# A change to a kernel

A Trainium2 kernel in Tile. Each change is traced through the code before it is run; then its result is given, and at the end why.

## The inputs

From the reference program:

~~~python
D_MODEL = 2048
BATCH = 1
SEQ = 256
DEPTH = 1
CTX_LEN = 256
GRID_W = 64
Q_BLOCK = 128
ROPE_THETA = 10000.0
NORM_EPS = 1e-6
MLA_HEADS = 8
MLA_Q_LORA = 768
MLA_KV_LORA = 512
MLA_NOPE = 128
MLA_ROPE = 64
MLA_V = 128
GQA_HEADS = 8
GQA_KV_HEADS = 2
GQA_HEAD_DIM = 128
D_FF = 5632
CONV_W = 3
N_BRANCH = 2
KV_COLS = MLA_KV_LORA + MLA_ROPE + 2 * GQA_KV_HEADS * GQA_HEAD_DIM
Q_COLS = MLA_Q_LORA + GQA_HEADS * GQA_HEAD_DIM
GATE_COLS = N_BRANCH * D_MODEL
IN_COLS = KV_COLS + Q_COLS + GATE_COLS
KV_SPLITS = [MLA_KV_LORA, MLA_KV_LORA + MLA_ROPE, MLA_KV_LORA + MLA_ROPE + GQA_KV_HEADS * GQA_HEAD_DIM]
kernel_name = "hybrid_mla_gqa_convffn_dit_prefix"
_drawn_inputs = setup_inputs
def setup_inputs(seed: int = 0) -> dict:
    key = jax.random.key(seed)
    ks = jax.random.split(key, 24)
    f32 = jnp.float32
    def nrm(k, shape, scale):
        return jax.random.normal(k, shape, f32) * scale
    def gain(k, shape):
        return 1.0 + 0.01 * jax.random.normal(k, shape, f32)
    L, D = DEPTH, D_MODEL
    return {
        "x": nrm(ks[0], (BATCH, SEQ, D), 1.0),
        "c": nrm(ks[1], (BATCH, D), 1.0),
        "ctx": nrm(ks[2], (BATCH, CTX_LEN, D), 1.0),
        "c_ctx": nrm(ks[3], (D,), 0.5),
        "w_ada": nrm(ks[4], (L, D, 6 * D), 0.5 * D ** -0.5),
        "b_ada": nrm(ks[5], (L, 6 * D), 0.01),
        "norm1_g": gain(ks[6], (L, D)),
        "w_in": nrm(ks[7], (L, D, IN_COLS), D ** -0.5),
        "mla_q_norm_g": gain(ks[8], (L, MLA_Q_LORA)),
        "w_q_up": nrm(ks[9], (L, MLA_Q_LORA, MLA_HEADS * (MLA_NOPE + MLA_ROPE)), MLA_Q_LORA ** -0.5),
        "mla_kv_norm_g": gain(ks[10], (L, MLA_KV_LORA)),
        "w_kv_up": nrm(ks[11], (L, MLA_KV_LORA, MLA_HEADS * (MLA_NOPE + MLA_V)), MLA_KV_LORA ** -0.5),
        "gqa_q_norm_g": gain(ks[12], (L, GQA_HEAD_DIM)),
        "gqa_k_norm_g": gain(ks[13], (L, GQA_HEAD_DIM)),
        "w_br_a": nrm(ks[14], (L, MLA_HEADS * MLA_V, D), (MLA_HEADS * MLA_V) ** -0.5),
        "w_br_b": nrm(ks[15], (L, GQA_HEADS * GQA_HEAD_DIM, D), (GQA_HEADS * GQA_HEAD_DIM) ** -0.5),
        "w_out": nrm(ks[16], (L, D, D), D ** -0.5),
        "norm2_g": gain(ks[17], (L, D)),
        "w_up": nrm(ks[18], (L, D, 2 * D_FF), D ** -0.5),
        "conv_w": nrm(ks[19], (L, CONV_W, 2 * D_FF), CONV_W ** -0.5),
        "conv_b": nrm(ks[20], (L, 2 * D_FF), 0.01),
        "w_down": nrm(ks[21], (L, D_FF, D), D_FF ** -0.5),
        "final_norm_g": gain(ks[22], (D,)),
    }
def setup_inputs(seed=0):
    import zlib
    import numpy as np
    out = dict(_drawn_inputs(seed))
    spreads = {}
    factors = {'ctx': 4.397,
     'c_ctx': 3.467,
     'b_ada': 6.384,
     'norm1_g': 8.0,
     'mla_q_norm_g': 8.0,
     'w_q_up': 4.285,
     'mla_kv_norm_g': 8.0,
     'gqa_q_norm_g': 8.0,
     'gqa_k_norm_g': 8.0,
     'norm2_g': 8.0,
     'conv_b': 8.0,
     'final_norm_g': 5.664}
    for name, (base, spread) in spreads.items():
        noise = np.random.default_rng([zlib.crc32(name.encode()), seed]).standard_normal(out[name].shape)
        drawn = base * np.exp(spread * noise) if base else spread * noise
        out[name] = __import__('jax').numpy.asarray(drawn.astype(out[name].dtype))
    for name, factor in factors.items():
        out[name] = (out[name] * factor).astype(out[name].dtype)
    return out
~~~

## The kernel

This version passes the check below. Parts that the changes do not touch are left out, as marked.

~~~python
from contextlib import ExitStack
import numpy as np
import concourse.bass as bass
import concourse.tile as tile
from concourse import mybir
from concourse.masks import make_identity
F32 = mybir.dt.float32
F32R = mybir.dt.float32r
AF = mybir.ActivationFunctionType
ALU = mybir.AluOpType
AX = mybir.AxisListType
ENG = mybir.EngineType
P = 128
D = 2048
KT = D // P
T = 256
NTOK = 512
CQ0, QB0, GA0 = 1088, 1856, 2880
FF = 5632
FT = FF // P
H = 8
EPS = 1e-6
TAIL = 3
CHUNKS = (2, 3, 3, 4, 4)
def free(ap):
    n = 1
    for s in ap.shape[1:]:
        n *= s
    return n
class Pace:
    def __init__(self):
        self.pe = 0.0
        self.left = {"dve": 0.0, "act": 0.0, "dma": 0.0}
        self.lanes = []
        self.busy = False
    def tensor(self, us):
        self.pe += us
        for k in self.left:
            self.left[k] = max(0.0, self.left[k] - us)
    def add(self, gen, after=0.0, limit=2.0, dma=1e9, prio=1):
        lane = [gen, self.pe + after, limit, dma, prio]
        self.lanes.append(lane)
        self.lanes.sort(key=lambda x: x[4])
        return gen
    def limit(self, gen, limit):
        for lane in self.lanes:
            if lane[0] is gen:
                lane[2] = limit
# ... lines 49 to 63 left out
    def step(self, lane):
        d = next(lane[0], None)
        if d is None:
            self.lanes.remove(lane)
        else:
            lane[1] = self.pe + d
        return True
    def run(self, gen):
        for _ in gen:
            self.tick()
    def finish(self, *gens):
        gens = list(gens)
        self.lanes = [x for x in self.lanes if not any(x[0] is g for g in gens)]
        while gens:
            gens = [g for g in gens if next(g, None) is not None]
    def settle(self, keep=()):
        for lane in list(self.lanes):
            if not any(lane[0] is k for k in keep):
                self.finish(lane[0])
class Engine:
    def __init__(self, eng, pace, key):
        self.eng, self.pace, self.key = eng, pace, key
# ... lines 86 to 101 left out
def build(tc, a):
    with ExitStack() as es:
        es.enter_context(tc.manual_schedule(engines={ENG.PE}))
        _build(tc, tc.nc, es, a)
def _build(tc, nc, es, a):
    pace = Pace()
    PE, POOL = nc.tensor, nc.gpsimd
    ACT, DVE = Engine(nc.scalar, pace, "act"), Engine(nc.vector, pace, "dve")
    run, finish = pace.run, pace.finish
    big = es.enter_context(tc.tile_pool(name="big", bufs=1))
    ring = es.enter_context(tc.tile_pool(name="ring", bufs=4))
    units = es.enter_context(tc.tile_pool(name="units", bufs=3))
    cst = es.enter_context(tc.tile_pool(name="cst", bufs=1))
    tmp = es.enter_context(tc.tile_pool(name="tmp", bufs=3))
    psum = es.enter_context(tc.tile_pool(name="psum", bufs=8, space=bass.MemoryType.PSUM))
    def bank():
        return psum.tile([P, 512], F32, tag="bank", name="bank")
    def slot(tag, shape, dt=F32):
        return big.tile(shape, dt, tag=tag, name=f"s{tag}")
    def small(n, tag="st", bufs=8):
        return tmp.tile([P, n], F32, tag=tag, name=tag, bufs=bufs)
    def scratch(shape, dt=F32):
        return tmp.tile(shape, dt, tag="P", name="scratch", bufs=4)
    def load(src, shape):
        r = ring.tile(shape, F32, tag="raw", name="raw")
        nc.sync.dma_start(r, src)
        pace.left["dma"] += free(r) * P * 4 / 357e3
        return r
    def hi_lo(hi, lo, src):
        ACT.copy(hi, src)
        DVE.tensor_sub(lo, src, hi.bitcast(F32))
    def split(src, shape):
        h = units.tile(shape, F32R, tag="hi", name="hi")
        l = units.tile(shape, F32R, tag="lo", name="lo")
        hi_lo(h, l, src)
        return h, l
    ready = []
    def prepare(n):
        while len(ready) < n:
            u = next(stream, None)
            if u is None:
                break
            ready.append(u)
    def take(ahead=None):
        prepare(1 + (AHEAD if ahead is None else ahead))
        return ready.pop(0)
    def mm(out, lhsT, rhs, start, stop):
        n = free(rhs)
        pace.tensor(n * 0.417e-3 if rhs.dtype == F32R else max(n, 256) * 1.67e-3)
        PE.matmul(out, lhsT, rhs, start=start, stop=stop, skip_group_check=True)
    def mm3(out, lh, ll, rh, rl, first, last):
        mm(out, lh, rh, first, False)
        mm(out, lh, rl, False, False)
        mm(out, ll, rh, False, last)
    def transpose(out, src, n=P):
        pace.tensor(0.11)
        PE.transpose(out, src, ident[:n, :n])
    def flat(ap):
        return ap.rearrange("p a b -> p (a b)")
    mhalf = cst.tile([P, 16], F32, name="mhalf")
    DVE.memset(mhalf, -0.5)
    warm = cst.tile([P, 1], F32, name="warm")
    ACT.activation(warm, mhalf[:, 0:1], AF.Exp)
    ident = cst.tile([P, P], F32, name="ident")
    make_identity(nc, ident)
    ones = cst.tile([P, P], F32, name="ones")
    POOL.memset(ones, 1.0)
    cs = cst.tile([P, 16, 32], F32, name="cs")
    POOL.memset(cs, 0.0)
    def rstd(out, sums, n, cnt, extra=None):
        m = small(8)
        DVE.tensor_scalar(out=m[:, :n], in0=sums, scalar1=1.0 / cnt, scalar2=EPS, op0=ALU.mult, op1=ALU.add)
        POOL.tensor_tensor(out=out, in0=m[:, :n], in1=mhalf[:, :n], op=ALU.pow)
        if extra is not None:
            DVE.tensor_scalar(out=out, in0=out, scalar1=extra, scalar2=None, op0=ALU.mult)
    xin = [slot(g, [P, D]) for g in ("ZC0", "K2", "G2", "G3")]
    def load_tokens(cnd):
        src = a["ctx"][0] if cnd else a["x"][0]
        for t in range(2):
            nc.sync.dma_start(xin[2 * cnd + t], src[t * P:(t + 1) * P, :])
    load_tokens(0)
    craw = tmp.tile([P, 2, 16], F32, tag="craw", bufs=1, name="craw")
    nc.sync.dma_start(craw[:, 0, :], a["c"][0].rearrange("(p j) -> p j", j=16))
    nc.sync.dma_start(craw[:, 1, :], a["c_ctx"].rearrange("(p j) -> p j", j=16))
    def silu_c():
        ex = tmp.tile([P, 2, 16], F32, tag="cex", bufs=1, name="cex")
        ACT.activation(ex, craw, AF.Exp, scale=-1.0)
        DVE.tensor_scalar(out=ex, in0=ex, scalar1=1.0, scalar2=None, op0=ALU.add)
        DVE.reciprocal(ex, ex)
        DVE.tensor_mul(cs.rearrange("p j c -> p c j")[:, 0:2, :], craw, ex)
    rows = slot("ZC1", [P, P])
    vec = cst.tile([P, 5, P], F32, name="vec")
# ... lines 194 to 203 left out
    def turn_vectors(i, n, src):
        ps = bank()
        for j in range(n):
            transpose(ps[:, j * P:(j + 1) * P], src[:, j * P:(j + 1) * P])
        DVE.tensor_copy(vec[:, i:i + n, :], ps[:, :n * P].rearrange("p (a b) -> p a b", b=P))
# ... lines 209 to 212 left out
    tabA = cst.tile([P, 2, 2, 64], F32, name="tabA")
# ... lines 214 to 239 left out
    def norm_tokens(cnd):
        rb = cst.tile([P, T], F32, name=f"rb{cnd}") if False else scratch([P, T])
        rr = []
        def spread(t, ss):
            r = small(1)
            rstd(r, ss, 1, D)
            rt = tmp.tile([P, P], F32, tag="rr", name="rr", bufs=2)
            DVE.tensor_copy(rt, r.broadcast_to([P, P]))
            rr.append(rt)
        for t in range(2):
# ... lines 250 to 253 left out
            else:
                s4 = small(4)
                for i in range(4):
                    ACT.activation(scratch([P, 512]), xin[2 + t][:, i * 512:(i + 1) * 512], AF.Square,
                                   accum_out=s4[:, i:i + 1])
                    yield 0.0
                DVE.reduce_sum(ss, s4, axis=AX.X)
            spread(t, ss)
        def turn(k2):
            ps = bank()
            for k in range(2):
                for t in range(2):
                    transpose(ps[:, (2 * k + t) * P:(2 * k + t + 1) * P],
                              xin[2 * cnd + t][:, (k2 + k) * P:(k2 + k + 1) * P])
            return k2, ps
        def scale(k2, ps):
            DVE.tensor_mul(xn[k2 // 4][:, k2 % 4:k2 % 4 + 2, cnd * T:(cnd + 1) * T],
                           ps.rearrange("p (k t) -> p k t", t=T), rb[:, None, :].broadcast_to([P, 2, T]))
# ... lines 272 to 292 left out
    def gemv_chunk(ci):
# ... lines 294 to 296 left out
        ps = bank()
        for j0 in range(0, 16, jn):
# ... lines 299 to 307 left out
            yield
        sb = scratch([P, 512])
        ACT.copy(sb[:, :cols], ps[:, :cols])
        tp = bank().rearrange("p (k c) -> p k c", c=P)
        for k in range(nk):
            transpose(tp[:, k, :], sb[:, k * P:(k + 1) * P])
        md = tmp.tile([P, 2, 4, 2], F32, tag="md", bufs=3, name="md")
# ... lines 315 to 338 left out
    s2col = cst.tile([P, KT], F32, name="s2col")
    a2col = cst.tile([P, KT], F32, name="a2col")
    gb = {}
    ada_done = set()
    def ada_rest():
        for vname, v, gslot in (("sh2", 3, None), ("sc2", 4, None), ("g2", 5, "K1")):
            for sec in range(2):
# ... lines 346 to 348 left out
                acc = tmp.tile([P, 1024], F32, tag="acc", bufs=1, name="acc")
# ... lines 350 to 360 left out
                if gslot is None:
                    ps = bank()
                    for g in range(2):
                        mm(ps[32 * g:32 * g + 32, :], ones[:, 0:32], acc[:, g * 512:(g + 1) * 512], True, True)
                    sb = scratch([P, 512])
                    ACT.copy(sb[0:64, :], ps[0:64, :])
                    yield 1.5
# ... lines 368 to 378 left out
                else:
                    if sec == 0:
                        gb[vname] = slot(gslot, [P, D])
                    for g in range(2):
                        c = slice(g * 512, (g + 1) * 512)
                        br = tmp.tile([1, 512], F32, tag="P", name="br", bufs=4)
# ... lines 385 to 398 left out
    sel = cst.tile([P, 2, P], F32, name="sel")
# ... lines 400 to 402 left out
    def gate1_sums():
        sums = tmp.tile([P, 1024], F32, tag="acc", bufs=1, name="sums")
# ... lines 405 to 418 left out
    def gate1_rows():
        gb["g1"] = slot("K1", [P, D])
        for n in range(4):
            br = tmp.tile([1, 512], F32, tag="P", name="br", bufs=4)
            nc.sync.dma_start(br, a["b_ada"][0:1, 2 * D + n * 512:2 * D + (n + 1) * 512])
            ps = bank()
            mm(ps, sel[:, n % 2, :], gb["sums"][:, (n // 2) * 512:(n // 2 + 1) * 512], True, False)
            mm(ps, ones[0:1, :], br, False, True)
            ACT.copy(gb["g1"][:, n * 512:(n + 1) * 512], ps)
            yield 1.0
# ... lines 429 to 431 left out
    def evac(key, first, pairs):
        def steps():
            for dst, ps in pairs:
                if first:
                    ACT.copy(dst, ps)
                else:
                    DVE.tensor_add(dst, ps, dst)
                yield 0.0
        if key in evacs:
            finish(evacs[key])
        evacs[key] = pace.add(steps(), limit=LIM_EVAC, prio=0)
    def w_rows(kt0, kn, c0, cn):
        return w_in[kt0 * P:(kt0 + kn) * P, c0:c0 + cn].rearrange("(k p) c -> p k c", p=P)
    def group_T(ps, w, mov, first, last):
        wh, wl = w
        mh, ml = mov
        for n in range(wh.shape[1] // P):
            mm3(ps[n // 2][:, (n % 2) * T:(n % 2 + 1) * T], wh[:, n * P:(n + 1) * P], wl[:, n * P:(n + 1) * P],
                mh, ml, first and n % 2 == 0, last)
    def zk(zt, k):
        return zt[:, 0, k, :], zt[:, 1, k, :]
    def halves(nk):
        return [(k0, min(2, nk - k0)) for k0 in range(0, nk, 2)]
    def block_a(ci):
        kt0, nk, z = starts[ci], CHUNKS[ci], zs[ci]
        if ci == 0:
            acc["kv"] = [slot(f"K0{n}", [P, NTOK]) for n in range(4)]
            acc["pe"] = cst.tile([64, NTOK], F32, name="acc_pe")
        ps = [bank() for _ in range(5)]
# ... lines 461 to 474 left out
        ps = [bank() for _ in range(4)]
# ... lines 476 to 485 left out
    def block_c(ci):
        kt0, nk, z = starts[ci], CHUNKS[ci], zs[ci]
        if ci == 0:
            acc["cq"] = slot("K1", [P, 6, T])
        ps = [bank() for _ in range(3)]
        for kk in range(nk):
            group_T(ps, take(), zk(z[0], kk), kk == 0, kk == nk - 1)
            yield
        evac("c", ci == 0, [(flat(acc["cq"][:, 2 * n:2 * n + 2, :]), ps[n]) for n in range(3)])
# ... lines 495 to 498 left out
        ps = [bank() for _ in range(4)]
# ... lines 500 to 511 left out
    def gview(i, n):
        return flat(gates[i][:, 2 * n:2 * n + 2, :])
    def block_g(cis, g):
        if cis[0] == 0:
            gates[g] = slot(f"G{g}", [P, 8, T])
        ps = [bank() for _ in range(4)]
        ks = [(ci, k) for ci in cis for k in range(CHUNKS[ci])]
        for i, (ci, k) in enumerate(ks):
            group_T(ps, take(), zk(zs[ci][0], k), i == 0, i == len(ks) - 1)
            yield
        evac(f"g{g}", cis[0] == 0, [(gview(g, n), ps[n]) for n in range(4)])
    def order(ci):
        if ci == nch - 1:
            return "bdca"
        o = ORDER0 if ci == 0 else ORDERM
        return "".join(x for x in o if x in "abcd") if ci == nch - 2 else o
    def rows2(w, nk, c0, cn, kt0=0):
        for k0, kn in halves(nk):
            r = load(w[(kt0 + k0) * P:(kt0 + k0 + kn) * P, c0:c0 + cn].rearrange("(k p) c -> p k c", p=P), [P, kn, cn])
            for k in range(kn):
                yield split(r[:, k, :], [P, cn])
    def weights():
        def wb(ci):
            r = load(w_rows(starts[ci], CHUNKS[ci], 576, 512), [P, CHUNKS[ci], 512])
            for k0, kn in halves(CHUNKS[ci]):
                yield split(r[:, k0:k0 + kn, :], [P, kn, 512])
        def win(ci, c0, cn):
            return rows2(w_in, CHUNKS[ci], c0, cn, starts[ci])
# ... lines 540 to 570 left out
    def lane_next(ci, gap):
        for _ in gemv_chunk(ci):
            yield gap
        for cnd in range(2):
            yield from make_z(ci, cnd)
    with tc.manual_schedule(engines={ENG.DVE, ENG.Activation}):
        g0 = gemv_chunk(0)
        for i, _ in enumerate(norm_tokens(0)):
            if i == 3:
                next(g0)
        turn_vectors(0, 1, rows)
        for _ in g0:
            pass
        for _ in make_z(0, 0):
            pass
    def lane_ctx():
        yield from norm_tokens(1)
        yield from make_z(0, 1)
    for ci in range(nch - 1):
        nxt = lane_next(ci + 1, (GAP0, GAP1, GAP2, GAP3)[ci])
        lc = None
        if ci > 0:
            pace.add(nxt, limit=NXT_LIM)
        if ci == REST_CI:
            pace.add(rest, after=REST_AFTER, limit=REST_LIM, dma=REST_DMA, prio=9)
        if ci == 2:
            pace.add(lane_tables(), after=5.0, limit=1.0, prio=8)
        for i, b in enumerate(order(ci)):
            if ci == 0 and i == CTX_AT:
                load_tokens(1)
                lc = pace.add(lane_ctx(), after=CTX_AFTER, limit=CTX_LIM, prio=0)
                pace.add(nxt, limit=NXT_LIM0)
            if lc is not None and b in "ab":
                finish(lc)
                lc = None
            run(block_g([ci], int(b)) if b in "0123" else {"a": block_a, "b": block_b, "c": block_c, "d": block_d}[b](ci))
        finish(nxt)
    last = nch - 1
    zo, zl_ = f"ZL{nch % 2}", f"ZL{last % 2}"
    run(block_b(last))
    run(block_d(last))
    pace.settle([rest])
    def rope(dst, src, cc, ssn, heads, q, tA, tB):
        d = 4 * q
        DVE.tensor_mul(tA.rearrange("p (h d) -> p h d", d=d), src.rearrange("p (h d) -> p h d", d=d),
                       cc.unsqueeze(1).broadcast_to([P, heads, d]))
        sv = src.rearrange("p (h x y q) -> p h x y q", x=2, y=2, q=q)
        tv = tB.rearrange("p (h x y q) -> p h x y q", x=2, y=2, q=q)
        nv = ssn.rearrange("p (x y q) -> p x y q", x=2, y=2)
        for y in range(2):
            DVE.tensor_mul(tv[:, :, :, y, :], sv[:, :, :, 1 - y, :],
                           nv[:, :, y, :].unsqueeze(1).broadcast_to([P, heads, 2, q]))
        DVE.tensor_add(dst, tA, tB)
    ssq = cst.tile([P, 2, 8], F32, name="ssq")
    rq = cst.tile([P, 2, 8], F32, name="rq")
    B = {}
    def head_squares(src, out):
        junk = tmp.tile([P, P], F32, tag="junk", bufs=2, name="junk")
        ACT.activation(junk, src, AF.Square, accum_out=out)
    def prep_b():
        kb, qb = acc["b"], acc["qb"]
        vb = slot("X3", [P, 2, 4, 2 * P], F32R)
        v_raw, kn = kb[:, :, 256:512], kb[:, :, 0:256]
        ssk, rk = small(8), small(8)
        for t in range(4):
            for h in range(2):
                head_squares(kn[:, t, h * P:(h + 1) * P], ssk[:, 2 * t + h:2 * t + h + 1])
            yield 0.0
        rstd(rk, ssk, 8, P)
        for t in range(2):
            for h in range(H):
                head_squares(qb[:, t, h * P:(h + 1) * P], ssq[:, t, h:h + 1])
                if h % 4 == 3:
                    yield 0.0
            rstd(rq[:, t, :], ssq[:, t, :], 8, P, float(P) ** -0.5)
        for t in range(4):
            k4 = kn[:, t, :].rearrange("p (h d) -> p h d", d=P)
            DVE.tensor_mul(k4, k4, rk[:, 2 * t:2 * t + 2].unsqueeze(2).broadcast_to([P, 2, P]))
            if t < 2:
                rt = scratch([P, 2, 256])
                rope(kn[:, t, :], kn[:, t, :], tabG[:, 1, 0, t, :], tabG[:, 1, 1, t, :], 2, 32, rt[:, 0, :], rt[:, 1, :])
            else:
                DVE.tensor_mul(k4, k4, gqk[:, 1, :].unsqueeze(1).broadcast_to([P, 2, P]))
            yield 0.0
        kbT = slot("X2", [P, 2, 2, NTOK], F32R)
        qbh = slot("X0", [P, 4, 512], F32R)
        qbl = slot("X1", [P, 4, 512], F32R)
        B.update(vb=vb, kT=kbT, qh=qbh, ql=qbl)
        def q_rope(t, h4):
            v = qb[:, t, h4 * 512:(h4 + 1) * 512]
            rope(v, v, tabG[:, 0, 0, t, :], tabG[:, 0, 1, t, :], 4, 32, scratch([P, 512]), scratch([P, 512]))
        def q_turn(h2):
            ps = bank()
            for h in range(2):
                for t in range(2):
                    transpose(ps[:, (2 * h + t) * P:(2 * h + t + 1) * P],
                              qb[:, t, (2 * h2 + h) * P:(2 * h2 + h + 1) * P])
            hi_lo(qbh[:, h2, :], qbl[:, h2, :], ps)
        q_rope(0, 0)
        yield 0.0
        for h in range(2):
            ps = bank()
            for t in range(4):
                transpose(ps[:, t * P:(t + 1) * P], kn[:, t, h * P:(h + 1) * P])
            hi_lo(kbT[:, 0, h, :], kbT[:, 1, h, :], ps)
            yield 0.0
        q_rope(1, 0)
        yield 0.0
        hi_lo(vb[:, 0], vb[:, 1], v_raw)
        yield 1.0
        q_turn(0)
        yield 0.0
        q_rope(0, 1)
        yield 0.0
        q_turn(1)
        yield 0.0
        q_rope(1, 1)
        yield 2.0
        q_turn(2)
        yield 0.0
        q_turn(3)
        yield 0.0
    exps = []
    def attn_head(passes, scale, v, oh, ol, ptag):
        pp = []
        for t in range(2):
            s = bank()
            ops = passes(t)
            for i, (l, r) in enumerate(ops):
                mm(s, l, r, i == 0, i == len(ops) - 1)
            mx, nb, sm, rc = small(1), small(1), small(1), small(1)
            DVE.reduce_max(mx, s, axis=AX.X)
            DVE.tensor_scalar(out=nb, in0=mx, scalar1=scale(t), scalar2=-1.0, op0=ALU.mult, op1=ALU.mult)
            p = scratch([P, NTOK])
            exps.append(ACT.activation(p, s, AF.Exp, bias=nb, scale=scale(t), accum_out=sm))
            DVE.reciprocal(rc, sm)
            ACT.activation(p, p, AF.Copy, scale=rc)
            pp.append(p)
            if t == 0:
                yield 0.0
        yield ATT1
        ptp = [bank(), bank()]
        for t in range(2):
            for kb in range(4):
                transpose(ptp[kb // 2][:, (kb % 2) * T + t * P:(kb % 2) * T + (t + 1) * P],
                          pp[t][:, kb * P:(kb + 1) * P])
        pt = slot(ptag, [P, 2, 4, T], F32R)
        for b in range(2):
            hi_lo(flat(pt[:, 0, 2 * b:2 * b + 2, :]), flat(pt[:, 1, 2 * b:2 * b + 2, :]), ptp[b])
        yield ATT2
        o = bank()
        for kb in range(4):
            vh, vl = v(kb)
            mm3(o[:, :T], vh, vl, pt[:, 0, kb, :], pt[:, 1, kb, :], kb == 0, kb == 3)
        ACT.copy(oh, o[:, :T])
        if ol is not None:
            DVE.tensor_sub(ol, o[:, :T], oh.bitcast(F32))
        yield 0.0
    def head_b(h):
        hk = h // 4
        if h == 0:
            B["o"] = slot("Y0", [P, H, T])
        ob = B["o"]
        kbT, qbh, qbl, vb = B["kT"], B["qh"], B["ql"], B["vb"]
        kh, kl = kbT[:, 0, hk, :], kbT[:, 1, hk, :]
        def passes(t):
            c = slice((h % 2) * T + t * P, (h % 2) * T + (t + 1) * P)
            qh, ql = qbh[:, h // 2, c], qbl[:, h // 2, c]
            return [(qh, kh), (qh, kl), (ql, kh)]
        return attn_head(passes, lambda t: rq[:, t, h:h + 1],
                         lambda kb: (vb[:, 0, kb, hk * P:(hk + 1) * P], vb[:, 1, kb, hk * P:(hk + 1) * P]),
                         ob[:, h, :], None, f"K{2 + h % 2}")
    rqa = cst.tile([P, 2], F32, name="rqa")
    kpp = cst.tile([P, 2, NTOK], F32R, name="kpp")
    A = {}
    def squares(blocks, out):
        ACT.activation(out, blocks[0], AF.Square)
        for b in blocks[1:]:
            s = scratch([P, NTOK])
            ACT.activation(s, b, AF.Square)
            DVE.tensor_add(out, out, s)
            yield 0.0
    def prep_cq():
        cq = acc["cq"]
        sq = scratch([P, NTOK])
        yield from squares([flat(cq[:, 2 * i:2 * i + 2, :]) for i in range(3)], sq)
        yield 2.0
        ps = bank()
        for t in range(2):
            for i in range(2):
                mm(ps[:, t:t + 1], sq[:, i * T + t * P:i * T + (t + 1) * P], ones[:, 0:1], t + i == 0, i == 1)
        rstd(rqa, ps[:, 0:2], 2, 768, float(192) ** -0.5)
        qh = slot("ZC0", [P, 6, T], F32R)
        ql = slot("ZC1", [P, 6, T], F32R)
        for n in range(6):
            ACT.activation(qh[:, n, :], cq[:, n, :], AF.Copy, scale=qng[:, n:n + 1])
            DVE.scalar_tensor_tensor(out=ql[:, n, :], in0=cq[:, n, :], scalar=qng[:, n:n + 1],
                                     in1=qh[:, n, :].bitcast(F32), op0=ALU.mult, op1=ALU.subtract)
            if n % 2:
                yield 0.0
        A["qh"], A["ql"] = qh, ql
    def prep_kpe():
        ps = bank().rearrange("p (t d) -> p t d", d=P)
        for t in range(4):
            transpose(ps[:, t, 0:64], acc["pe"][:, t * P:(t + 1) * P], 64)
        kr = tmp.tile([P, 4, 64], F32, tag="kr", bufs=1, name="kr")
        DVE.tensor_copy(kr, ps[:, :, 0:64])
        yield 0.0
        t1 = tmp.tile([P, 2, 64], F32, tag="kt1", bufs=1, name="kt1")
        for t in range(2):
            rope(kr[:, t, :], kr[:, t, :], tabA[:, 0, t, :], tabA[:, 1, t, :], 1, 16, t1[:, 0, :], t1[:, 1, :])
        yield 0.0
        ph, pl = scratch([P, 4, P]), scratch([P, 4, P])
        for i in range(2):
            DVE.tensor_copy(ph[:, :, 64 * i:64 * i + 64].bitcast(F32R), kr)
        POOL.memset(pl[:, :, 64:128], 0.0)
        DVE.tensor_sub(pl[:, :, 0:64], kr, ph[:, :, 0:64])
        yield 2.5
        for i, s in enumerate((ph, pl)):
            ps = bank()
            for t in range(4):
                transpose(ps[:, t * P:(t + 1) * P], s[:, t, :])
            ACT.copy(kpp[:, i, :], ps)
            yield 0.0
    def prep_ckv():
        kv = acc["kv"]
        sq = scratch([P, NTOK])
        yield from squares(kv, sq)
        yield 2.0
        ps = bank()
        for t in range(4):
            mm(ps[:, t:t + 1], sq[:, t * P:(t + 1) * P], ones[:, 0:1], t == 0, True)
        r = small(4)
        rstd(r, ps[:, 0:4], 4, 512)
        yield 1.8
        rbp = bank()
        for t in range(4):
            rr = tmp.tile([P, P], F32, tag="rr", name="rr", bufs=2)
            DVE.tensor_copy(rr, r[:, t:t + 1].broadcast_to([P, P]))
            mm(rbp[:, t * P:(t + 1) * P], rr, ident, t == 0, True)
        rb = scratch([P, NTOK])
        ACT.copy(rb, rbp)
        yield 0.5
        kh, kl = slot("K1", [P, 4, NTOK], F32R), []
        for n in range(4):
            y = scratch([P, NTOK])
            DVE.scalar_tensor_tensor(out=y, in0=kv[n], scalar=kvg[:, n:n + 1],
                                     in1=rb, op0=ALU.mult, op1=ALU.mult)
            kl.append(slot(f"K0{n}", [P, NTOK], F32R))
            hi_lo(kh[:, n, :], kl[n], y)
            yield 0.0
        A["kh"], A["kl"] = kh, kl
    def lane_heads_b(par):
        for h in range(par, H, 2):
            yield from head_b(h)
    def lane_latents():
        yield from prep_cq()
        yield from prep_ckv()
        yield from prep_kpe()
    pace.limit(rest, REST_LIM_B)
    lb = pace.add(prep_b(), limit=1.2)
    run(block_c(last))
    run(block_a(last))
    finish(evacs["a"], evacs["c"])
    lh = [lane_heads_b(i) for i in range(2)]
    ll = lane_latents()
    for g in range(4):
        run(block_g([last - 1, last], g))
        if g == 0:
            finish(lb)
            for i in range(2):
                pace.add(lh[i], after=4.0 * i, limit=LIM_ATT)
            pace.add(ll, limit=LIM_LAT, prio=3)
    finish(ll)
    def q_up(u):
        cqh, cql = A["qh"], A["ql"]
        ps = [bank() for _ in range(2)]
        pq = bank()
        for kt in range(6):
            wh, wl = take()
            for hh in range(4):
                c = slice(hh * 192, hh * 192 + P)
                mm3(ps[hh // 2][:, (hh % 2) * T:(hh % 2 + 1) * T], wh[:, c], wl[:, c], cqh[:, kt, :], cql[:, kt, :],
                    kt == 0 and hh % 2 == 0, kt == 5)
            vh = wh.rearrange("p (h c) -> p h c", c=192)[:, :, P:192]
            vl = wl.rearrange("p (h c) -> p h c", c=192)[:, :, P:192]
            for t in range(2):
                c = slice(t * P, (t + 1) * P)
                mm3(pq[:, t * T:(t + 1) * T], cqh[:, kt, c], cql[:, kt, c], vh, vl, kt == 0 and t == 0, kt == 5)
            yield
        A[u] = ps, pq
    def lane_q(u):
        ps, pq = A[u]
        if u == 0:
            A.update(nh=slot("X0", [P, 4, 512], F32R), nl=slot("X1", [P, 4, 512], F32R), qpk=slot("X2", [P, 2, H, P]),
                     p=slot("X3", [P, 4, 512], F32R))
        qpk, qp = A["qpk"], A["p"]
        for n in range(2):
            hi_lo(A["nh"][:, 2 * u + n, :], A["nl"][:, 2 * u + n, :], ps[n])
            yield 0.0
        tA, tB = scratch([P, 512]), scratch([P, 512])
        for t in range(2):
            c = slice(t * T, (t + 1) * T)
            rope(tA[:, c], pq[:, c], tabA[:, 0, t, :], tabA[:, 1, t, :], 4, 16, tA[:, c], tB[:, c])
            yield 0.0
        qv = tA.rearrange("p (t h d) -> p t h d", t=2, d=64)
        qk = qpk[:, :, 4 * u:4 * u + 4, :]
        for t in range(2):
            DVE.tensor_copy(qk[:, t, :, 0:64].bitcast(F32R), qv[:, t])
            DVE.tensor_sub(qk[:, t, :, 64:128], qv[:, t], qk[:, t, :, 0:64])
        yield 1.5
        for h2 in range(2 * u, 2 * u + 2):
            pt = bank()
            for h in range(2):
                for t in range(2):
                    transpose(pt[:, (2 * h + t) * P:(2 * h + t + 1) * P], qpk[:, t, 2 * h2 + h, :])
            ACT.copy(qp[:, h2, :], pt)
            yield 0.0
    pace.limit(rest, REST_LIM_Q)
    run(q_up(0))
    finish(*lh)
    lq = [pace.add(lane_q(0), limit=3.0, prio=0)]
    run(q_up(1))
    finish(lq[0])
    lq.append(pace.add(lane_q(1), limit=3.0, prio=0))
    def branch(oh, ol, done, before=None):
        for g in range(2):
            ps = [bank() for _ in range(4)]
            for h in range(H):
                if before is not None and h == 6 and g == 0:
                    before()
                group_T(ps, take(), (oh[:, h, :], ol[:, h, :]), h == 0, h == H - 1)
                yield
            def end(g=g, ps=ps):
                for n in range(4):
                    done(g, n, ps[n])
                    yield 0.0
            pace.add(end(), limit=LIM_EVAC, prio=0)
    obh = slot(zl_, [P, H, T], F32R)
    obl = slot(zo, [P, H, T], F32R)
    for h in range(H):
        hi_lo(obh[:, h, :], obl[:, h, :], B["o"][:, h, :])
    def lane_sigmoid():
        for g in (2, 3, 0, 1):
            for n in range(4):
                with tc.issue_after(exps[7 * 2 + 1].ins):
                    ACT.activation(gview(g, n), gview(g, n), AF.Sigmoid)
                yield 0.0
    ls = pace.add(lane_sigmoid(), limit=1.0)
    run(branch(obh, obl, lambda g, n, ps: DVE.tensor_mul(gview(2 + g, n), ps, gview(2 + g, n)),
               lambda: finish(ls)))
    finish(lq[1])
    oah = slot(zl_, [P, H, T], F32R)
    oal = slot("X2", [P, H, T], F32R)
    ckh, ckl = A["kh"], A["kl"]
    qnh, qnl, qp = A["nh"], A["nl"], A["p"]
    def kv_pair(pr):
        pk = [bank() for _ in range(2)]
        pv = [bank() for _ in range(2)]
        for u in range(2):
            wh, wl = take()
            for k in range(2):
                kt = 2 * u + k
                for h in range(2):
                    c = slice(h * 256, h * 256 + P)
                    mm3(pk[h], wh[:, k, c], wl[:, k, c], ckh[:, kt, :], ckl[kt], kt == 0, kt == 3)
                yield
                vh = wh[:, k, :].rearrange("p (h c) -> p h c", c=256)[:, :, P:256]
                vl = wl[:, k, :].rearrange("p (h c) -> p h c", c=256)[:, :, P:256]
                for t in range(4):
                    c = slice(t * P, (t + 1) * P)
                    mm3(pv[t // 2][:, (t % 2) * T:(t % 2 + 1) * T], ckh[:, kt, c], ckl[kt][:, c], vh, vl,
                        kt == 0 and t % 2 == 0, kt == 3)
                yield
        pairs[pr] = (pk, pv)
    pairs = [None] * 4
    def take_kv(pr):
        pk, pv = pairs[pr]
        kk = slot(f"ZC{pr % 2}", [P, 2, 2, NTOK], F32R)
        vv = slot(("Y0", zo)[pr % 2], [P, 2, 2, 512], F32R)
        for i in range(2):
            hi_lo(kk[:, 0, i, :], kk[:, 1, i, :], pk[i])
            yield 0.0
        for i in range(2):
            hi_lo(vv[:, 0, i, :], vv[:, 1, i, :], pv[i])
            yield 0.0
        taken[pr] = kk, vv
    taken = [None] * 4
    def head_a(h):
        kk, vv = taken[h // 2]
        hh = h % 2
        def passes(t):
            c = slice(hh * T + t * P, hh * T + (t + 1) * P)
            qh, ql, qq = qnh[:, h // 2, c], qnl[:, h // 2, c], qp[:, h // 2, c]
            kh, kl = kk[:, 0, hh, :], kk[:, 1, hh, :]
            return [(qh, kh), (qh, kl), (ql, kh), (qq, kpp[:, 0, :]), (qq, kpp[:, 1, :])]
        def vat(kb):
            c = slice((kb % 2) * T + hh * P, (kb % 2) * T + (hh + 1) * P)
            return vv[:, 0, kb // 2, c], vv[:, 1, kb // 2, c]
        return attn_head(passes, lambda t: rqa[:, t:t + 1], vat, oah[:, h, :], oal[:, h, :], f"K{2 + hh}")
    def lane_a(par):
        for pr in range(4):
            while pairs[pr] is None or (par and taken[pr] is None):
                yield 0.2
            if par:
                yield ATT3
            else:
                yield from take_kv(pr)
            yield from head_a(2 * pr + par)
    while DBG[0] < hold[0] or DBG[0] % 8:
        next(rest)
    while hold[0] == 32 and "sc2" not in ada_done:
        next(rest)
    la = [pace.add(lane_a(i), limit=LIM_ATT, prio=1 + i) for i in range(2)]
    g1s = gate1_sums()
    for pr in range(4):
        for i, _ in enumerate(kv_pair(pr)):
            pace.tick()
            if i % 2:
                next(g1s, None)
    for _ in g1s:
        pace.tick()
    hold[0] = 64
    pace.limit(rest, REST_LIM_W)
    lg = pace.add(gate1_rows(), after=3.0, prio=5)
    mgh = [slot(f"X{i}", [P, 8, T], F32R) for i in range(2)]
    mgl = [slot(f"ZC{i}", [P, 8, T], F32R) for i in range(2)]
    def merge(g, n, ps):
        ga = gview(g, n)
        DVE.tensor_mul(ga, ps, ga)
        DVE.tensor_add(ga, ga, gview(2 + g, n))
        hi_lo(flat(mgh[g][:, 2 * n:2 * n + 2, :]), flat(mgl[g][:, 2 * n:2 * n + 2, :]), ga)
    run(branch(oah, oal, merge, lambda: finish(*la)))
    pace.settle([rest])
    x2 = [slot(f"K{2 + t}", [P, D]) for t in range(2)]
    for t in range(2):
        nc.sync.dma_start(x2[t], a["x"][0, t * P:(t + 1) * P, :])
    ss2 = cst.tile([P, 2, 4], F32, name="ss2")
    def residual(ps, gate, t, n, ss):
        c = slice(n * 512, (n + 1) * 512)
        m = scratch([P, 512])
        DVE.tensor_mul(m, ps, gate[:, c])
        DVE.tensor_add(x2[t][:, c], x2[t][:, c], m)
        ACT.activation(m, x2[t][:, c], AF.Square, accum_out=ss[:, t, n:n + 1])
    def w_out_group(g):
        ps = [bank() for _ in range(4)]
        def prod(kt, b, w):
            t, n = b // 2, b % 2
            c = slice(t * P, (t + 1) * P)
            mm3(ps[b], mgh[kt // 8][:, kt % 8, c], mgl[kt // 8][:, kt % 8, c],
                w[0][:, n * 512:(n + 1) * 512], w[1][:, n * 512:(n + 1) * 512], kt == 0, kt == KT - 1)
        for kt in range(KT - 2):
            w = take()
            for b in range(4):
                prod(kt, b, w)
            yield
        w = [take(), take(1)]
        for b in range(4):
            for k in range(2):
                prod(KT - 2 + k, b, w[k])
        yield
        def end():
            for b in range(4):
                residual(ps[b], gb["g1"], b // 2, 2 * g + b % 2, ss2)
                yield 0.0
        if g == 0:
            pace.add(end(), limit=LIM_EVAC, prio=0)
        banks.extend(ps)
    banks = []
    run(w_out_group(0))
    while "sc2" not in ada_done:
        next(rest)
    pace.lanes = [x for x in pace.lanes if x[0] is not rest]
    run(w_out_group(1))
    pace.settle()
    r2 = cst.tile([P, 2], F32, name="r2")
    def normed(t, n):
        y = scratch([P, 512])
        DVE.tensor_scalar(out=y, in0=x2[t][:, n * 512:(n + 1) * 512], scalar1=r2[:, t:t + 1], scalar2=None,
                          op0=ALU.mult)
        return y
    first = []
    def row_scale(t):
        s = small(1)
        DVE.reduce_sum(s, ss2[:, t, :], axis=AX.X)
        rstd(r2[:, t:t + 1], s, 1, D)
    z2h = [slot(f"ZL{i}", [P, 8, T], F32R) for i in range(2)]
    z2l = [slot(f"X{2 + i}", [P, 8, T], F32R) for i in range(2)]
    def z2_parts():
        for n in range(4):
            xh = [normed(t, n) for t in range(2)] if n else first
            for j in range(0, 4, 2):
                ps = bank()
                for k in range(2):
                    for t in range(2):
                        transpose(ps[:, (2 * k + t) * P:(2 * k + t + 1) * P], xh[t][:, (j + k) * P:(j + k + 1) * P])
                zf2 = scratch([P, 2, T])
                for k in range(2):
                    kt = 4 * n + j + k
                    pv, zf = ps[:, k * T:(k + 1) * T], zf2[:, k, :]
                    hv, lv = z2h[kt // 8][:, kt % 8, :], z2l[kt // 8][:, kt % 8, :]
                    ACT.activation(hv, pv, AF.Identity, bias=s2col[:, kt:kt + 1], scale=a2col[:, kt:kt + 1])
                    DVE.tensor_scalar(out=zf, in0=pv, scalar1=a2col[:, kt:kt + 1], scalar2=s2col[:, kt:kt + 1],
                                      op0=ALU.mult, op1=ALU.add)
                    DVE.tensor_sub(lv, zf, hv.bitcast(F32))
                yield
    hid = []
    hslots = ("G0", "G1", "G2", "G3", "X0", "X1")
    def conv(dst, ps, col):
        ACT.activation(dst, ps, AF.Identity, bias=cb_col[:, col:col + 1], scale=cw[1][:, col:col + 1])
        DVE.scalar_tensor_tensor(out=dst[:, 1:T], in0=ps[:, 0:T - 1], scalar=cw[0][:, col:col + 1],
                                 in1=dst[:, 1:T], op0=ALU.mult, op1=ALU.add)
        DVE.scalar_tensor_tensor(out=dst[:, 0:T - 1], in0=ps[:, 1:T], scalar=cw[2][:, col:col + 1],
                                 in1=dst[:, 0:T - 1], op0=ALU.mult, op1=ALU.add)
    def h_split(kt):
        hx = slot(("ZC0", "ZC1", "G2")[kt % 3] if kt > 24 else f"ZC{kt % 2}", [P, 2, T], F32R)
        hi_lo(hx[:, 0, :], hx[:, 1, :], hid[kt // 8][:, kt % 8, :])
        return hx
    def up_group(g, half, zgen=None):
        nt = min(8, FT - 8 * g)
        if half == 0:
            hid.append(slot(hslots[g], [P, nt, T]))
        hs = hid[g]
        c0 = half * FF + g * 1024
        ps = [bank() for _ in range(nt // 2)]
        for kt in range(KT):
            w = take()
            if zgen is not None and kt % 2 == 0:
                next(zgen, None)
            group_T(ps, w, (z2h[kt // 8][:, kt % 8, :], z2l[kt // 8][:, kt % 8, :]), kt == 0, kt == KT - 1)
            yield
        def end():
            for n2 in range(nt // 2):
                hv = flat(hs[:, 2 * n2:2 * n2 + 2, :])
                d = hv if half == 0 else scratch([P, 512])
                for i in range(2):
                    conv(d[:, i * T:(i + 1) * T], ps[n2][:, i * T:(i + 1) * T], c0 // P + 2 * n2 + i)
                    yield 0.0
                if half == 0:
                    ACT.activation(hv, hv, AF.Silu)
                else:
                    DVE.tensor_mul(hv, hv, d)
                yield 0.0
        if "up" in evacs:
            finish(evacs["up"])
        evacs["up"] = pace.add(end(), limit=LIM_EVAC, prio=0)
    zgen = z2_parts()
    with tc.manual_schedule(engines={ENG.DVE, ENG.Activation}):
        for b in range(4):
            residual(banks[4 + b], gb["g1"], b // 2, 2 + b % 2, ss2)
            if b == 2:
                row_scale(0)
        first.append(normed(0, 0))
        row_scale(1)
        first.append(normed(1, 0))
        next(zgen)
        prepare(3)
    pace.add(rest, after=20.0, limit=REST_LIM_U, dma=REST_DMA, prio=9)
    for g in range(6):
        for half in range(2):
            run(up_group(g, half, zgen if g + half == 0 else None))
    finish(evacs["up"])
    finish(rest)
    fg = slot("Y0", [P, D])
    nc.sync.dma_start(fg, a["final_norm_g"].partition_broadcast(P))
    w_d = a["w_down"][0]
    ps = [[bank() for _ in range(4)] for _ in range(2)]
    def down_mm(hx, kt, t, n, wh, wl):
        c = slice(t * P, (t + 1) * P)
        mm3(ps[t][n], hx[:, 0, c], hx[:, 1, c], wh, wl, kt == 0, kt == FT - 1)
    def down():
        for kt in range(FT - TAIL):
            for u in range(2):
                hx, wh, wl = take()
                for t in range(2):
                    for n in range(2):
                        d = slice(n * 512, (n + 1) * 512)
                        down_mm(hx, kt, t, 2 * u + n, wh[:, d], wl[:, d])
                yield
            if kt == 4:
                pace.settle()
    run(down())
    tail = []
    wslots = ("ZL0", "ZL1", "X2", "X3", "G0", "G1")
    for i in range(TAIL):
        kt = FT - TAIL + i
        hx = slot(("ZC0", "ZC1", "G2")[kt % 3], [P, 2, T], F32R)
        hi_lo(hx[:, 0, :], hx[:, 1, :], hid[kt // 8][:, kt % 8, :])
        r = load(w_d[kt * P:(kt + 1) * P, :], [P, D])
        w = []
        for u in range(2):
            wt = slot(wslots[2 * i + u], [P, 2, 1024], F32R)
            hi_lo(wt[:, 0, :], wt[:, 1, :], r[:, u * 1024:(u + 1) * 1024])
            w.append(wt)
        tail.append((kt, hx, w))
    ss3 = cst.tile([P, 2, 4], F32, name="ss3")
    def close(t, outs):
        s, r3 = small(1), small(1)
        DVE.reduce_sum(s, ss3[:, t, :], axis=AX.X)
        rstd(r3, s, 1, D)
        for n in range(4):
            c = slice(n * 512, (n + 1) * 512)
            if t == 1 and n % 2 == 0:
                DVE.tensor_scalar(out=outs[n], in0=outs[n], scalar1=r3, scalar2=None, op0=ALU.mult)
            else:
                ACT.activation(outs[n], outs[n], AF.Copy, scale=r3)
            nc.sync.dma_start(a["out"][0, t * P:(t + 1) * P, c], outs[n])
    for t in range(2):
        outs = []
        for n in range(4):
            for kt, hx, w in tail:
                d = slice((n % 2) * 512, (n % 2 + 1) * 512)
                down_mm(hx, kt, t, n, w[n // 2][:, 0, d], w[n // 2][:, 1, d])
            residual(ps[t][n], gb["g2"], t, n, ss3)
            c = slice(n * 512, (n + 1) * 512)
            y = scratch([P, 512]) if t == 1 and n == 3 else x2[t][:, c]
            DVE.tensor_mul(y, x2[t][:, c], fg[:, c])
            outs.append(y)
        close(t, outs)
DBG = [0]
AHEAD = 2
ORDER0 = "cd01ab23"
ORDERM = "abcd0123"
CTX_AT = 2
CTX_AFTER = 2.0
CTX_LIM = 1.5
NXT_LIM0 = 1.2
REST_LIM_B = 0.8
REST_LIM_Q = 2.0
REST_LIM_W = 0.5
REST_LIM_U = 0.5
GAP0, GAP1, GAP2, GAP3 = 8.0, 8.0, 13.0, 9.0
REST_CI = 1
REST_AFTER = 10.0
NXT_LIM = 1.2
LIM_EVAC = 2.5
LIM_ATT = 4.0
ATT1 = 4.0
ATT2 = 1.5
REST_DMA = 6.0
REST_LIM = 0.5
LIM_LAT = 1.2
ATT3 = 2.0
REST_GAP1 = 0.0
REST_HOLD = 24
_INS = ["x", "c", "ctx", "c_ctx", "w_ada", "b_ada", "norm1_g", "w_in", "mla_q_norm_g", "w_q_up",
        "mla_kv_norm_g", "w_kv_up", "gqa_q_norm_g", "gqa_k_norm_g", "w_br_a", "w_br_b", "w_out",
        "norm2_g", "w_up", "conv_w", "conv_b", "w_down", "final_norm_g"]
def _rope_tables(rot):
    f = np.float32
    half = rot // 2
    pos = np.arange(T)
    grid = np.stack([pos // 64, pos % 64], axis=1).astype(f)
    inv = np.power(f(10000.0), -np.arange(0, half, 2, dtype=f) / f(half)).astype(f)
    ang = (grid[:, :, None] * inv).astype(f)
    c, s = np.cos(ang).astype(f), np.sin(ang).astype(f)
    cc = np.stack([c, c], axis=2).reshape(T, rot)
    ss = np.stack([-s, s], axis=2).reshape(T, rot)
    return np.ascontiguousarray(np.stack([cc, ss]))
def kernel(**inputs):
    import concourse.bacc as _bacc
    from concourse.bass_utils import run_bass_kernel_spmd as _run
    nc = _bacc.Bacc("TRN2", target_bir_lowering=False, num_devices=1, dynamic_dma_scratch_size=1024)
    arrays, a = {}, {}
    given = {n: np.ascontiguousarray(inputs[n]) for n in _INS}
    given["ropeA"] = _rope_tables(64)
    given["ropeB"] = _rope_tables(128)
    for name, v in given.items():
        arrays[f"in_{name}"] = v
        a[name] = nc.dram_tensor(f"in_{name}", v.shape, mybir.dt.from_np(v.dtype), kind="ExternalInput").ap()
    a["out"] = nc.dram_tensor("out", (1, T, D), F32, kind="ExternalOutput").ap()
    with tile.TileContext(nc) as tc:
        build(tc, a)
    r = _run(nc, [arrays], core_ids=[0])
    return r.results[0]["out"]
~~~

## The check

Each version is built for the chip and then run in the instruction-level simulator with its race detector on. The run must end, and the outputs must be finite and agree with the reference within bounds. A version can fail by a data race, a semaphore race, a deadlock, NaN or inf, wrong values, a read of memory that it has not written, or a refusal by the build. The simulator fills memory that was never written with NaN and refuses most reads of bytes that still belong to an earlier tile. Tile gives a tile its slot at its first write; tiles of one tag take their slots in the order in which the code first writes them, while other ready work may be reordered; a deadlock over slots is found when the kernel is built.

## Change 1, to the kernel above

~~~diff
--- before.py
+++ after.py
@@ -773,7 +773,7 @@
         ps = bank().rearrange("p (t d) -> p t d", d=P)
         for t in range(4):
             transpose(ps[:, t, 0:64], acc["pe"][:, t * P:(t + 1) * P], 64)
-        kr = tmp.tile([P, 4, 64], F32, tag="kr", bufs=1, name="kr")
+        kr = tmp.tile([P, 4, 64], F32, tag="zf", bufs=1, name="kr")
         DVE.tensor_copy(kr, ps[:, :, 0:64])
         yield 0.0
         t1 = tmp.tile([P, 2, 64], F32, tag="kt1", bufs=1, name="kt1")
@@ -1061,13 +1061,13 @@
             xh = [normed(t, n) for t in range(2)] if n else first
             for j in range(0, 4, 2):
                 ps = bank()
-                for k in range(2):
-                    for t in range(2):
+                for t in range(2):
+                    for k in range(2):
                         transpose(ps[:, (2 * k + t) * P:(2 * k + t + 1) * P], xh[t][:, (j + k) * P:(j + k + 1) * P])
-                zf2 = scratch([P, 2, T])
                 for k in range(2):
                     kt = 4 * n + j + k
-                    pv, zf = ps[:, k * T:(k + 1) * T], zf2[:, k, :]
+                    zf = tmp.tile([P, T], F32, tag="zf", bufs=1, name="zf")
+                    pv = ps[:, k * T:(k + 1) * T]
                     hv, lv = z2h[kt // 8][:, kt % 8, :], z2l[kt // 8][:, kt % 8, :]
                     ACT.activation(hv, pv, AF.Identity, bias=s2col[:, kt:kt + 1], scale=a2col[:, kt:kt + 1])
                     DVE.tensor_scalar(out=zf, in0=pv, scalar1=a2col[:, kt:kt + 1], scalar2=s2col[:, kt:kt + 1],
~~~

### Trace

1. The diff, by hunk.
 - Hunk 1, `prep_kpe`: `kr`, `[P, 4, 64]` F32 from `tmp`, changes its tag from "kr" to "zf", `bufs=1`.
 - Hunk 2, `z2_parts`: the transposes of one `ps` bank go from k-outer, t-inner to t-outer, k-inner.
 - Hunk 2 also drops `zf2 = scratch([P, 2, T])` (tag "P", 4 slots). In its place each k gets `zf = tmp.tile([P, T], F32, tag="zf", bufs=1)`.

2. Size of the shared slot. `kr` is 4*64*4 = 1024 bytes per partition and `zf` is 256*4 = 1024 bytes. Tag "kr" goes and tag "zf" comes at the same size, so by the printed lines growth is nil. Lines of `make_z` are left out, so whether they also use a tag "zf" in `tmp` cannot be seen and is not guessed at.

3. Can `kr` still be alive when the first `zf` wants the only slot? `kr` is first written by `DVE.tensor_copy(kr, ps[:, :, 0:64])`, then read and rewritten by four-part `rope` calls for t = 0, 1. Its last readers are the two copies into `ph` and `DVE.tensor_sub(pl[:, :, 0:64], kr, ph[:, :, 0:64])`. All are traced inside `ll`, which `finish(ll)` exhausts before `q_up(0)`. The first `zf` comes at `next(zgen)` after `w_out_group(1)`. For the slot, its write therefore waits only on DVE instructions traced long before, none of which depends on anything in `z2_parts`. The slot frees without a cycle.

4. Does one slot for `zf` deadlock within the loop? For n=0, j=0, k=0: `tensor_scalar` writes `zf`, then `DVE.tensor_sub(lv, zf, hv.bitcast(F32))` reads it. For k=1 the new tile's first write is `tensor_scalar`, which needs the k=0 `tensor_sub` finished. That instruction needs `hv`, written by ACT from `ps`, and nothing of k=1. A middle trip, n=2, j=0 (kt 8, 9), behaves alike, with `z2h[1]` and `z2l[1]` at index 0 and 1. The last, n=3, j=2, k=1, has kt=15, index 7. Every tile has its last reader traced before the next tile's writer, on the same engine, so even the manually scheduled first call orders DVE as scalar, sub, scalar, sub. No wait points forward.

5. Could the k=1 `tensor_scalar` overwrite `zf` while the k=0 `tensor_sub` still reads? The Trainium skill says the drain on the Vector engine does not stand in for a semaphore on a read-after-write, so queue order alone would not be the argument. Here both the write-to-read edge on `zf` and the release edge between successive tiles are dependencies Tile records and waits for. That closes the race question for both.

6. Who writes the bytes read? `zf` is `[P, 256]`, fully written by `tensor_scalar` from `pv`, `ps[:, k*256:(k+1)*256]`, before `tensor_sub` reads all 256 columns. Shapes of `pv`, `zf`, `hv`, `lv` are all `[P, 256]`. Operands are legal: one PSUM tensor input for `tensor_scalar`, and SBUF F32 inputs for `tensor_sub`. No narrower PSUM write appears.

7. Transpose order. Old columns in 128s: (k,t) = (0,0)→0, (0,1)→1, (1,0)→2, (1,1)→3. New issue order is t=0: 0, 2; then t=1: 1, 3. The destination expression `(2 * k + t) * P` and source `xh[t][:, (j + k) * P:...]` are unchanged, so the four blocks cover all 512 columns with the same data. Does the order disturb `has_written`? The skill's PSUM page says `first_mm` clears bits and not data, and that several transposes packed in one bank are fine because nothing accumulates. No matmul adds into this `ps`, so the order is immaterial.

8. First call: `first` holds `normed(0, 0)` and `normed(1, 0)` before `next(zgen)`, so `xh[1]` exists. In later trips `xh` is built before the j loop. PE's fixed order has the t=1 transposes last, and both `xh` tiles depend only on DVE work traced earlier. No PE wait reverses.

9. Scratch rotation. Tag "P" loses one allocation per j. Live at once were two `normed` tiles and one or two `zf2`; now two `normed` only. For n=1 the new `normed` tiles want slots of earlier `m` or `first` tiles, whose last accesses (ACT squares, transposes) precede them in trace order. The order of tiles in the tag keeps every release ahead of its claimant, and pressure drops.

10. Remaining name check: is `zf2` used after removal? Only the removed lines named it; `zf` is now bound inside the loop before both uses.

11. Weighing. No fault was found. The riskiest new access is the second `zf` write onto the single slot; it is closed by the preceding `DVE.tensor_sub(lv, zf, hv.bitcast(F32))`, which depends on nothing later. The unseen tags in `make_z` leave a little doubt. The forecast is that the version passes.

Verdict before the run: it passes the check (chance of passing: 92 in 100).

### Result

The version passed the check.

## Why change 1 passed

A near version was refused by the build:

~~~text
ValueError: Not enough space for pool "tmp" with 17.1875 kb per partition, max_allocated=0 in MemoryType.SB. There was 16.875 kb per partition left
  Pool allocated at kernel.py:115
  line 1243, in kernel: build(tc, a)
  line 103, in build: with ExitStack() as es:
~~~

From that version to this one:

~~~diff
--- before.py
+++ after.py
@@ -774,5 +774,5 @@
         for t in range(4):
             transpose(ps[:, t, 0:64], acc["pe"][:, t * P:(t + 1) * P], 64)
-        kr = tmp.tile([P, 4, 64], F32, tag="kr", bufs=1, name="kr")
+        kr = tmp.tile([P, 4, 64], F32, tag="zf", bufs=1, name="kr")
         DVE.tensor_copy(kr, ps[:, :, 0:64])
         yield 0.0
~~~

The change could most easily have broken on SBUF space. `zf = tmp.tile([P, T], F32, tag="zf", bufs=1, name="zf")` is 256*4 = 1024 bytes per partition, and `kr`, `[P, 4, 64]`, is also 1024.

The near version differs only in leaving `kr` under its own tag "kr". Its pool "tmp" then needs 17.1875 KiB with 16.875 left, 0.3125 KiB (320 bytes) too much, and the build refuses. Giving `kr` the tag "zf" lets both tiles use one slot: by arithmetic 16.1875 KiB, 0.6875 below the limit. Dropping `zf2` could not pay for the new tag, because tag "P" still keeps its 4 slots.

The rule comes from the language of the code: tiles of one tag share `bufs` slots, sized to the largest. The message supplies the limit.

The sharing is safe because the last reader of `kr`, `DVE.tensor_sub(pl[:, :, 0:64], kr, ph[:, :, 0:64])`, is traced inside `ll`, exhausted by `finish(ll)` long before `zgen` starts. Among the `zf` tiles, `DVE.tensor_sub(lv, zf, hv.bitcast(F32))` ends each one before the next write. The swapped transposes keep their source and destination indices and accumulate nothing.

The trace in hindsight. The forecast was right. Step 2 decided it with equal sizes and no growth, and step 3 closed the price of the shared slot. One clause is false: step 8 says that the `xh` tiles depend only on DVE work, but `normed` reads `r2`, which `POOL.tensor_tensor` writes in `rstd`. That work is also traced earlier, so the conclusion of step 8 stands. Step 2 left open whether the left-out `make_z` uses a "zf" tag in `tmp`; the near version's refusal shows the separate tag did enlarge the pool, so no earlier "zf" slot of 1024 bytes existed there. Step 11 named the second `zf` write as riskiest, while the near run points to the space that step 2 had settled. The pass settles the slot-cycle doubts of steps 3, 4 and 9 for this build; behaviour on the chip was not run.

To carry over. When a change gives a temporary its own pool tag, add that tag's bytes to the pool even if a tile of another tag disappears; when it instead shares a one-slot tag, check that the earlier tile's last reader is traced before the later tile's first write and waits on nothing after it.
